# A change to a kernel

A Trainium2 kernel in Tile. Each change is traced through the code before it is run; then its result is given, and at the end why.

## The inputs

From the reference program:

~~~python
D_MODEL = 1024
BATCH = 1
SEQ = 256
DEPTH = 2
GRID_W = 64
CTX_LEN = 256
CHUNK = 128
A_GROUP_DIM = 128
A_GROUPS = D_MODEL // A_GROUP_DIM
D_A = A_GROUPS * A_GROUP_DIM
R_HEADS = 4
R_QK_DIM = D_MODEL // 8
R_V_DIM = D_MODEL // 4
D_RQK = R_HEADS * R_QK_DIM
D_RV = R_HEADS * R_V_DIM
D_IN = 2 * D_A + 2 * D_RQK + 2 * D_RV + 2 * D_MODEL
KV_START = 2 * D_A + D_RQK
KV_END = KV_START + D_RQK + D_RV
ROPE_BASE = 10000.0
MOE_GROUPS = 4
EXPERTS_PER_GROUP = 8
N_EXPERTS = MOE_GROUPS * EXPERTS_PER_GROUP
TOP_K = 2
EXPERT_FF = D_MODEL // 2
MOE_BLOCK = 128
EPS = 1e-6
kernel_name = 'hybrid_sgu_retention_hmoe_dit'
_drawn_inputs = setup_inputs
def setup_inputs(seed: int = 0) -> dict:
    key = jax.random.key(seed)
    ks = jax.random.split(key, 24)
    f32 = jnp.float32
    d = D_MODEL
    def nrm(k, shape, s):
        return jax.random.normal(k, shape, f32) * s
    base_logit = jnp.log(2.0 ** (5.0 + jnp.arange(R_HEADS, dtype=f32)) - 1.0)
    return {
        'x': nrm(ks[0], (BATCH, SEQ, d), 1.0),
        'c': nrm(ks[1], (BATCH, d), 1.0),
        'ctx': nrm(ks[2], (BATCH, CTX_LEN, d), 1.0),
        'c_ctx': nrm(ks[3], (d,), 1.0),
        'w_ada': nrm(ks[4], (DEPTH, d, 6 * d), 0.5 * d ** -0.5),
        'b_ada': nrm(ks[5], (DEPTH, 6 * d), 0.02),
        'g_mix': 1.0 + nrm(ks[6], (DEPTH, d), 0.02),
        'g_ffn': 1.0 + nrm(ks[7], (DEPTH, d), 0.02),
        'w_in': nrm(ks[8], (DEPTH, d, D_IN), d ** -0.5),
        'w_s': nrm(ks[9], (DEPTH, A_GROUPS, CHUNK, CHUNK), CHUNK ** -0.5),
        'b_s': 1.0 + nrm(ks[10], (DEPTH, A_GROUPS, CHUNK), 0.02),
        'g_sgu': 1.0 + nrm(ks[11], (DEPTH, D_A), 0.02),
        'decay_logit': base_logit + nrm(ks[12], (DEPTH, 2, R_HEADS), 0.1),
        'w_pa': nrm(ks[13], (DEPTH, D_A, d), D_A ** -0.5),
        'w_pb': nrm(ks[14], (DEPTH, D_RV, d), D_RV ** -0.5),
        'w_out': nrm(ks[15], (DEPTH, d, d), d ** -0.5),
        'w_group': nrm(ks[16], (DEPTH, d, MOE_GROUPS), d ** -0.5),
        'b_group': nrm(ks[17], (DEPTH, MOE_GROUPS), 0.01),
        'w_erouter': nrm(ks[18], (DEPTH, d, N_EXPERTS), d ** -0.5),
        'b_erouter': nrm(ks[19], (DEPTH, N_EXPERTS), 0.01),
        'w1': nrm(ks[20], (DEPTH, N_EXPERTS, d, EXPERT_FF), d ** -0.5),
        'w3': nrm(ks[21], (DEPTH, N_EXPERTS, d, EXPERT_FF), d ** -0.5),
        'w2': nrm(ks[22], (DEPTH, N_EXPERTS, EXPERT_FF, d), EXPERT_FF ** -0.5),
        'g_final': 1.0 + nrm(ks[23], (d,), 0.02),
    }
def setup_inputs(seed=0):
    import zlib
    import numpy as np
    out = dict(_drawn_inputs(seed))
    spreads = {}
    factors = {'g_mix': 4.774,
     'g_ffn': 3.173,
     'b_s': 5.356,
     'g_sgu': 8.0,
     'b_group': 8.0,
     'b_erouter': 6.847,
     'g_final': 2.905}
    for name, (base, spread) in spreads.items():
        noise = np.random.default_rng([zlib.crc32(name.encode()), seed]).standard_normal(out[name].shape)
        drawn = base * np.exp(spread * noise) if base else spread * noise
        out[name] = jnp.asarray(drawn.astype(out[name].dtype))
    for name, factor in factors.items():
        out[name] = (out[name] * factor).astype(out[name].dtype)
    return out
~~~

## The kernel

This version passes the check below. Parts that the changes do not touch are left out, as marked.

~~~python
import math
from contextlib import ExitStack
import numpy as np
import concourse.bass as bass
import concourse.tile as tile
from concourse import mybir
from concourse.masks import make_identity
from concourse._compat import with_exitstack
F32 = mybir.dt.float32
F32R = mybir.dt.float32r
BF16 = mybir.dt.bfloat16
I32 = mybir.dt.int32
# ... lines 13 to 17 left out
P = 128
D = 1024
KD = D // P
NX = 256
NTOK = 512
HEADS = 4
# ... lines 24 to 30 stand in the diff
FF = 512
CAP = 64
NBLK = EXPERTS + 16
# ... lines 34 to 40 stand in the diff
    ctx: ExitStack,
    tc: tile.TileContext,
# ... lines 43 to 45 left out
):
    nc = tc.nc
    depth = w_in.shape[0]
    V, S, G, T = nc.vector, nc.scalar, nc.gpsimd, nc.tensor
    const = ctx.enter_context(tc.tile_pool(name="const", bufs=1))
# ... lines 51 to 53 left out
    t2 = ctx.enter_context(tc.tile_pool(name="t2", bufs=9))
    sm = ctx.enter_context(tc.tile_pool(name="sm", bufs=1))
    ps = ctx.enter_context(tc.tile_pool(name="ps", bufs=8, space=PSUM))
    dr = ctx.enter_context(tc.tile_pool(name="dr", bufs=1, space=DRAM))
    ctx.enter_context(tc.manual_schedule(engines={mybir.EngineType.PE, mybir.EngineType.SP}))
# ... lines 59 to 62 left out
    def bank():
        return ps.tile([P, 512], F32, tag="mm", name=nm("mm"))
    def t2t(shape=(P, 512), dt=F32):
        return t2.tile(list(shape), dt, tag="t2", name=nm("t2"))
    def a4t(shape=(P, D), dt=F32):
        return a4.tile(list(shape), dt, tag="a4", name=nm("a4"))
    def u4t(shape=(P, D), dt=F32):
        return u4.tile(list(shape), dt, tag="u4", name=nm("u4"))
    def small(shape, dt=F32, tag=None, bufs=2):
        return sm.tile(list(shape), dt, tag=tag, name=nm(tag), bufs=bufs)
# ... lines 73 to 80 left out
    for i, src in enumerate((g_mix, g_sgu)):
# ... lines 82 to 85 left out
        src = x_d[0, t * P:(t + 1) * P] if t < 2 else ctx_d[0, (t - 2) * P:(t - 1) * P]
        nc.sync.dma_start(xt, src)
        xs.append(xt)
    ident = const.tile([P, P], F32, name="ident")
    make_identity(nc, ident)
    iota = const.tile([P, P], F32, name="iota")
    G.iota(iota, pattern=[[1, P]], base=0, channel_multiplier=0, allow_small_or_imprecise_dtypes=True)
    dist = const.tile([P, 2, NX], BF16, name="dist")
    G.iota(dist, pattern=[[-P, 2], [1, NX]], base=0, channel_multiplier=-1, allow_small_or_imprecise_dtypes=True)
    upper = const.tile([P, P], BF16, name="upper")
    V.tensor_scalar(out=upper, in0=dist[:, 0, 0:P], scalar1=0.0, scalar2=None, op0=ALU.is_gt)
# ... lines 97 to 101 left out
    ada_d = [dr.tile([2, 6 * D], F32, name=f"ada{l}") for l in range(depth)]
    dec = const.tile([P, 16], F32, name="dec")
    ENG3 = {mybir.EngineType.DVE, mybir.EngineType.Activation, mybir.EngineType.Pool}
    start = ExitStack()
    start.enter_context(tc.manual_schedule(engines=ENG3))
# ... lines 107 to 121 left out
        V.tensor_scalar(out=ax, in0=dec, scalar1=-1.0, scalar2=None, op0=ALU.mult)
        V.tensor_tensor(out=ax, in0=ax, in1=dec, op=ALU.min)
        yy = small([P, 16], tag="lgy", bufs=1)
        S.activation(yy, ax, AF.Exp)
        V.tensor_scalar(out=ax, in0=yy, scalar1=2.0, scalar2=None, op0=ALU.add)
        V.reciprocal(ax, ax)
        V.tensor_tensor(out=yy, in0=yy, in1=ax, op=ALU.mult)
        V.tensor_tensor(out=ax, in0=yy, in1=yy, op=ALU.mult)
# ... lines 130 to 134 left out
        V.tensor_tensor(out=acc, in0=acc, in1=yy, op=ALU.mult)
        V.tensor_scalar(out=ax, in0=dec, scalar1=0.0, scalar2=None, op0=ALU.min)
        V.scalar_tensor_tensor(out=lgf, in0=acc, scalar=-2.0, in1=ax, op0=ALU.mult, op1=ALU.add)
        V.tensor_scalar(out=lgs[:, 0], in0=lg[:, :, 1], scalar1=-1.0, scalar2=None, op0=ALU.mult)
        V.tensor_scalar(out=lgs[:, 1], in0=lg[:, :, 0], scalar1=float(NX), scalar2=None, op0=ALU.mult)
        V.tensor_scalar(out=lgs[:, 2], in0=lg[:, :, 1], scalar1=float(NX), scalar2=None, op0=ALU.mult)
    def rsqrt(dst, src):
        n = src.shape[-1]
        G.tensor_tensor(out=dst, in0=src, in1=mhalf[:, 0:n], op=ALU.pow)
    def rms_of(ss):
        V.tensor_scalar(out=ss, in0=ss, scalar1=1.0 / D, scalar2=EPS, op0=ALU.mult, op1=ALU.add)
# ... lines 146 to 151 left out
        S.activation(junk, xt, AF.Square, accum_out=ss)
# ... lines 153 to 158 left out
        V.tensor_tensor(out=lo, in0=rv, in1=hi.bitcast(F32), op=ALU.subtract)
        return hi, lo
    background = []
    deferred = []
# ... lines 163 to 169 stand in the diff
            deferred.pop(0)[1]()
    def defer(n, fn):
        deferred.append((ticks[0] + n, fn))
        deferred.sort(key=lambda d: d[0])
    def flush():
        while deferred:
            deferred.pop(0)[1]()
    def piece(src, c0, kh):
        raw = wp.tile([P, 4, 256], F32, tag="raw", name=nm("raw"))
        nc.sync.dma_start(raw, src[kh * 512:(kh + 1) * 512, c0:c0 + 256].rearrange("(k p) n -> p k n", p=P))
        return split_w(raw)
    def piece_qk(l, h, kh):
        raw = wp.tile([P, 4, 2, P], F32, tag="raw", name=nm("raw"))
        for i, c0 in enumerate((Q0, K0)):
            nc.sync.dma_start(raw[:, :, i], w_in[l, kh * 512:(kh + 1) * 512, c0 + h * DK:c0 + (h + 1) * DK].rearrange("(k p) n -> p k n", p=P))
        hi, lo = split_w(raw, (P, 8, 2, 64), raw.rearrange("p k i (f e) -> p (k i) e f", e=2))
        return (hi.rearrange("p (k i) e f -> p k (i e f)", i=2), lo.rearrange("p (k i) e f -> p k (i e f)", i=2))
    def mm3(out, sh, sl, mh, ml, first, last):
# ... lines 188 to 197 stand in the diff
                    i = mm3(o[:, 0:t1 - t0], wt[0][:, k, f * P:(f + 1) * P], wt[1][:, k, f * P:(f + 1) * P],
# ... lines 199 to 208 stand in the diff
                    i = mm3(o, ah[:, t0:t0 + P], al[:, t0:t0 + P],
                            wt[0][:, k], wt[1][:, k], kh == 0 and k == 0, kh == 1 and k == 3)
            tick()
        return os_, i
    def split_act(dst_hi, dst_lo, src, eng=None):
        S.activation(dst_hi, src, AF.Copy)
        (eng or G).tensor_tensor(out=dst_lo, in0=src, in1=dst_hi.bitcast(F32), op=ALU.subtract)
    def ada_steps(l, v, done, alloc=None, first=False):
# ... lines 217 to 242 left out
    def ada_cols(l, v, r, at=None):
# ... lines 244 to 247 left out
        ov = o[:, 0:256].rearrange("p (b j i) -> p b j i", b=2, j=4)
# ... lines 249 to 253 left out
    def ada_rows(l, v, r):
# ... lines 255 to 257 left out
        if v == 4:
            g = t2t((P, 256))
            G.memset(g, 0.0)
            for i in range(2):
                G.dma_start(g[i:P:32, :], g_ffn[l].rearrange("(j n) -> j n", j=4))
            V.scalar_tensor_tensor(out=r, in0=r, scalar=1.0, in1=g, op0=ALU.add, op1=ALU.mult)
# ... lines 264 to 270 stand in the diff
            o = bank()
            for k in range(KD):
# ... lines 273 to 278 left out
    def load_router(l):
        nc.sync.dma_start(wr[l][:, :, 32:36], w_group[l].rearrange("(k p) n -> p k n", p=P))
        nc.sync.dma_start(wr[l][:, :, 0:32], w_erouter[l].rearrange("(k p) n -> p k n", p=P))
        for i in range(2):
            nc.sync.dma_start(rc[l][:, i, 32:36], b_group[l].partition_broadcast(P))
            nc.sync.dma_start(rc[l][:, i, 0:32], b_erouter[l].partition_broadcast(P))
    def load_gating(l):
        wsT = u4t((P, 8, P))
        wsr = u4t((P, 8, P))
        bsb = u4t((P, 8, P))
        q = nc.gpsimd if l else nc.sync
        q.dma_start(wsr, w_s[l].rearrange("g p q -> p g q"))
        q.dma_start(bsb, b_s[l].rearrange("g p -> (g p)").partition_broadcast(P).rearrange("q (g p) -> q g p", g=8))
        def turn():
            for hh in range(2):
                o = bank()
                for g in range(4):
                    T.transpose(o[:, g * P:(g + 1) * P], wsr[:, hh * 4 + g], ident)
                V.tensor_copy(wsT[:, hh * 4:hh * 4 + 4], o.rearrange("p (g q) -> p g q", g=4))
        return wsT, bsb, turn
    for l in range(depth):
        last = l == depth - 1
        nt = 2 if last else 4
        nq = nt * P
        ns = nt // 2
# ... lines 304 to 310 stand in the diff
                rs = rms_scale(xs[t])
                xx = u4t() if l and t < 2 else xs[t]
# ... lines 313 to 333 left out
        if not last:
            xx = normed(range(4))
# ... lines 336 to 344 stand in the diff
                    hk = u4t((P, 2, NTOK), F32R)
                    hx.append((hk[:, 0], hk[:, 1]))
# ... lines 347 to 350 left out
            gating = load_gating(0)
            defer(2, gating[2])
# ... lines 353 to 359 stand in the diff
                for k in range(KD):
                    if k % 2 == 0:
                        hk = u4t((P, 2, 2, NX), F32R)
# ... lines 363 to 370 stand in the diff
                    modulated(0, xi, *hx[k], k)
            hc = pairs()
# ... lines 373 to 377 left out
        fj = [(f, hx, 0, nq) for f in range(2)]
        tj = [(hx, t * P) for t in range(nt)]
        kvj = tj + [(hc, t * P) for t in range(2)] if last else tj
        qkj = fj + [(1, hc, 0, NX)] if last else fj
        units = []
        def pump(n):
            for _ in range(n):
                j = len(units)
                if j == EXPERTS * 12:
# ... lines 387 to 400 stand in the diff
                nc.sync.dma_start(tl, src)
# ... lines 402 to 413 stand in the diff
                V.bn_stats(stats[:, t, pc], dst)
        mv = small([P, 4, 2], tag="vmv", bufs=1)
# ... lines 416 to 418 left out
        V.tensor_scalar(out=vr[:, 0:nt], in0=mv[:, 0:nt, 1], scalar1=EPS, scalar2=None, op0=ALU.add)
# ... lines 420 to 423 left out
        def act_tiles():
            r = []
            per = NTOK // nq
            for k in range(KD):
                if k % per == 0:
                    tl = u4t((P, per, 2, nq), F32R)
                r.append((tl[:, k % per, 0], tl[:, k % per, 1]))
# ... lines 431 to 437 stand in the diff
                S.activation(gu[:, 0:nq], os_[gg][:, 0:nq], AF.Gelu_apprx_tanh)
                gus.append(gu)
            def gate_u(pc=pc, gus=gus):
                for gg in range(2):
# ... lines 442 to 450 left out
                    V.tensor_tensor(out=y[:, 0:nq], in0=y[:, 0:nq], in1=gus[gg][:, 0:nq], op=ALU.mult)
                    split_act(yT[g][0], yT[g][1], y[:, 0:nq])
# ... lines 453 to 465 stand in the diff
                m = mgt[:, len(mg) % (1024 // nq)]
                V.tensor_tensor(out=m, in0=os_[f][:, 0:nq], in1=sg[f][:, 0:nq], op=ALU.mult)
                mg.append(m)
        yT = act_tiles()
        for h in range(HEADS):
# ... lines 471 to 475 left out
            S.activation(dself, dself, AF.Exp)
# ... lines 477 to 483 stand in the diff
                o = os_[i]
                r = t2t()
# ... lines 486 to 527 left out
            def back(h=h, yb=yb):
                for f in range(2):
                    o = bank()
                    for t in range(nt):
                        T.transpose(o[:, t * P:(t + 1) * P], yb[:, t, f * P:(f + 1) * P], ident)
# ... lines 533 to 550 stand in the diff
                if len(sgb) * nq % 1024 == 0:
                    sgt = u4t((P, 1024 // nq, nq))
                s = sgt[:, len(sgb) % (1024 // nq)]
                S.activation(s, os_[f][:, 0:nq], AF.Sigmoid)
# ... lines 555 to 568 stand in the diff
            if l == 0:
                rt = u4t()
# ... lines 571 to 574 left out
        h2 = [u4t() for _ in range(nt)]
        lo = small([P, 4, 40], tag="lo", bufs=1)
        V.memset(lo[:, :, 36:40], LOW)
        lr = small([P, 4, 36], tag="lr", bufs=1)
        oh = small([P, 4, 2, EXPERTS], tag="oh", bufs=1)
        ohs = small([P, 4, EXPERTS], BF16, tag="ohs", bufs=1)
# ... lines 581 to 599 stand in the diff
                for f in range(2):
                    T.transpose(o[:, (2 * j + f) * P:(2 * j + f + 1) * P], h2[t][:, pc * 256 + f * P:pc * 256 + (f + 1) * P], ident)
            r = t2t()
            n = 2 * len(ts) * P
            S.activation(r[:, 0:n], o[:, 0:n], AF.Copy)
            return r
        def logits(pc, ts, r, o):
            for j, t in enumerate(ts):
                for f in range(2):
                    T.matmul(o[:, t * 36:(t + 1) * 36], lhsT=r[:, (2 * j + f) * P:(2 * j + f + 1) * P], rhs=wr[l][:, 2 * pc + f],
# ... lines 610 to 680 stand in the diff
        V.tensor_tensor(out=lo[:, 0:nt, 0:36].rearrange("p (s t) e -> p s t e", t=2), in0=lrv.rearrange("p (s t) e -> p s t e", t=2),
                        in1=rc[l][:, 0:ns, None, :].to_broadcast([P, ns, 2, 36]), op=ALU.add)
# ... lines 683 to 693 left out
        V.tensor_tensor(out=goh[:, 0:nt], in0=iota[:, None, 0:GROUPS].to_broadcast([P, nt, GROUPS]),
                        in1=gf[:, 0:nt].to_broadcast([P, nt, GROUPS]), op=ALU.is_equal)
        V.tensor_scalar(out=goh[:, 0:nt], in0=goh[:, 0:nt], scalar1=-LOW, scalar2=LOW, op0=ALU.mult, op1=ALU.add)
        ein = small([P, 4, EXPERTS], tag="ein", bufs=1)
        V.tensor_tensor(out=ein[:, 0:nt].rearrange("p t (g e) -> p t g e", g=GROUPS),
                        in0=lo[:, 0:nt, 0:32].rearrange("p t (g e) -> p t g e", g=GROUPS),
                        in1=goh[:, 0:nt, :, None].to_broadcast([P, nt, GROUPS, PER_GROUP]), op=ALU.add)
# ... lines 701 to 705 left out
        V.tensor_tensor(out=oh[:, 0:nt].rearrange("p t j e -> p (t j) e"),
                        in0=iota[:, None, 0:EXPERTS].to_broadcast([P, 2 * nt, EXPERTS]),
                        in1=ef[:, 0:nt].rearrange("p t j -> p (t j)")[:, :, None].to_broadcast([P, 2 * nt, EXPERTS]), op=ALU.is_equal)
        V.tensor_tensor(out=ohs[:, 0:nt], in0=oh[:, 0:nt, 0], in1=oh[:, 0:nt, 1], op=ALU.add)
# ... lines 710 to 726 left out
        V.tensor_reduce(out=pos[:, 0:W], in_=selv, axis=X, op=ALU.add)
        isov = small([P, 8], tag="isov", bufs=1)
        V.tensor_scalar(out=isov[:, 0:W], in0=pos[:, 0:W], scalar1=float(CAP), scalar2=None, op0=ALU.is_ge)
        slot = small([P, 8], tag="slot", bufs=1)
        V.scalar_tensor_tensor(out=slot[:, 0:W], in0=efv, scalar=float(CAP), in1=pos[:, 0:W], op0=ALU.mult, op1=ALU.add)
        V.scalar_tensor_tensor(out=slot[:, 0:W], in0=isov[:, 0:W], scalar=65536.0, in1=slot[:, 0:W], op0=ALU.mult, op1=ALU.add)
# ... lines 733 to 794 stand in the diff
            for n in range(2):
                src, w = o[n * 64:(n + 1) * 64, :], sw[n * 64:(n + 1) * 64, e2:e2 + 1]
                dh, dl = yh[e2 * 64:(e2 + 1) * 64, n], yl[e2 * 64:(e2 + 1) * 64, n]
                S.activation(dh, src, AF.Copy, scale=w)
                V.scalar_tensor_tensor(out=dl, in0=src, scalar=w, in1=dh.bitcast(F32), op0=ALU.mult, op1=ALU.subtract)
        def collect(pt, yh, yl, n, eng):
            for t in range(nt):
                for hh in range(2):
                    hs = slice(hh * 512, (hh + 1) * 512)
                    o = bank()
                    T.matmul(o, lhsT=pt[0:n, t * P:(t + 1) * P], rhs=yh[0:n, hh], start=True, stop=False)
                    T.matmul(o, lhsT=pt[0:n, t * P:(t + 1) * P], rhs=yl[0:n, hh], start=False, stop=True)
                    y = t2t()
# ... lines 808 to 817 stand in the diff
        ge = small([P, GROUPS], tag="ge", bufs=1)
# ... lines 819 to 822 left out
        V.tensor_tensor(out=dex[:, 0:nt], in0=em[:, 0:nt, 1:2], in1=em[:, 0:nt, 0:1], op=ALU.subtract)
        S.activation(dex[:, 0:nt], dex[:, 0:nt], AF.Exp)
        den = small([P, 4, 1], tag="den", bufs=1)
        V.tensor_scalar(out=den[:, 0:nt], in0=dex[:, 0:nt], scalar1=1.0, scalar2=None, op0=ALU.add)
        V.reciprocal(den[:, 0:nt], den[:, 0:nt])
        V.tensor_tensor(out=wgt[:, 0:nt, 0:1], in0=den[:, 0:nt], in1=gs[:, 0:nt], op=ALU.mult)
        V.tensor_tensor(out=wgt[:, 0:nt, 1:2], in0=wgt[:, 0:nt, 0:1], in1=dex[:, 0:nt], op=ALU.mult)
        wm = small([P, 4, EXPERTS], tag="wm", bufs=1)
        wt_ = t2t((P, 4, EXPERTS))
        for j in range(2):
# ... lines 833 to 839 stand in the diff
        V.tensor_scalar(out=ov, in0=cn, scalar1=float(CAP), scalar2=None, op0=ALU.is_gt)
# ... lines 841 to 845 left out
        V.tensor_tensor_scan(out=oe, data0=ov, data1=zero, initial=0.0, op0=ALU.add, op1=ALU.add)
        os2 = small([P, EXPERTS], tag="os2", bufs=1)
        V.tensor_tensor(out=os2, in0=oe, in1=ov, op=ALU.subtract)
        ost = small([P, 8], tag="ostart", bufs=1)
        V.tensor_tensor(out=selv, in0=ohv, in1=os2[:, None, :].to_broadcast([P, W, EXPERTS]), op=ALU.mult)
        V.tensor_reduce(out=ost[:, 0:W], in_=selv, axis=X, op=ALU.add)
# ... lines 852 to 865 left out
        for i in range(16):
            cmp_ = small([P, EXPERTS], tag="cmp")
            V.tensor_scalar(out=cmp_, in0=oe, scalar1=float(i), scalar2=None, op0=ALU.is_le)
# ... lines 869 to 908 stand in the diff
        with tc.If(nov > 0):
            with tc.For_i(0, nov, 1):
# ... lines 911 to 922 left out
                pm = places(base, CAP)
# ... lines 924 to 926 left out
                wo = t2t((P, 4, EXPERTS))
# ... lines 928 to 936 stand in the diff
                    src = wd[l, bass.ds(ev, 1)]
                    src = src.rearrange("o (k p) f -> p (o k) f", p=P) if m == KD else src.rearrange("o (s p) n -> p (o s) n", p=P)
                    q = m // 4
                    tls = []
                    for i in range(4):
                        tl = u4t((P, q, 1024 // q))
                        nc.sync.dma_start(tl, src[:, i * q:(i + 1) * q])
# ... lines 944 to 953 stand in the diff
                for n in range(2):
                    hs = slice(n * 512, (n + 1) * 512)
# ... lines 956 to 969 left out
def kernel(**inputs):
# ... lines 971 to 974 left out
    for name in _INS + ['rotary']:
        a = _rotary_table() if name == 'rotary' else np.ascontiguousarray(inputs[name])
        arrays[f"in_{name}_dram"] = a
        args.append(nc.dram_tensor(f"in_{name}_dram", a.shape, mybir.dt.from_np(a.dtype), kind="ExternalInput").ap())
    args.append(nc.dram_tensor("out_0_dram", (1, NX, D), F32, kind="ExternalOutput").ap())
# ... lines 980 to 983 left out
~~~

## The check

Each version is built for the chip and then run in the instruction-level simulator with its race detector on. The run must end, and the outputs must be finite and agree with the reference within bounds. A version can fail by a data race, a semaphore race, a deadlock, NaN or inf, wrong values, a read of memory that it has not written, or a refusal by the build. The simulator fills memory that was never written with NaN and refuses most reads of bytes that still belong to an earlier tile. Tile gives a tile its slot at its first write; tiles of one tag take their slots in the order in which the code first writes them, while other ready work may be reordered; a deadlock over slots is found when the kernel is built.

## Change 1, to the kernel above

~~~diff
--- before.py
+++ after.py
@@ -24,7 +24,6 @@
 DK = 128
 DV = 256
 GRID_W = 64
-EARLY = 24
 EXPERTS = 32
 GROUPS = 4
 PER_GROUP = 8
@@ -34,7 +33,7 @@
 EPS = 1e-6
 U0, VA0, Q0, K0, V0, GR0, GA0, GB0 = 0, 1024, 2048, 2560, 3072, 4096, 5120, 6144
 LOW = -3.0e38
-PRE = (((0, 0, 0, 0), (0, 2, 2, 2), (0, 2, 4), 15, 12), ((0, 2, 2, 2), (2, 3, 3, 2), (1, 2, 2), 12, 21))
+PRE = (((0, 0, 0, 3), (0, 2, 2, 2), (0, 2, 4), 17, 12), ((0, 2, 3, 4), (2, 3, 3, 2), (1, 2, 2), 12, 21))
 RING = (29, 33)
 @with_exitstack
 def hybrid_kernel(
@@ -163,7 +162,7 @@
     ticks = [0]
     def tick():
         ticks[0] += 1
-        for _ in range(2 if ticks[0] <= EARLY // 2 else 1):
+        for _ in range(3 if ticks[0] % 4 == 0 else 2):
             if background:
                 background.pop(0)()
         while deferred and deferred[0][0] <= ticks[0]:
@@ -188,10 +187,17 @@
         T.matmul(out, lhsT=sh, rhs=mh, start=first, stop=False)
         T.matmul(out, lhsT=sh, rhs=ml, start=False, stop=False)
         return T.matmul(out, lhsT=sl, rhs=mh, start=False, stop=last)
-    def feat_major(pieces, jobs):
+    coming, ready = [], []
+    def fill(n):
+        while len(ready) < n and coming:
+            ready.append(coming.pop(0)())
+    def take():
+        fill(3)
+        return ready.pop(0)
+    def feat_major(jobs):
         os_ = [bank() for _ in jobs]
         for kh in range(2):
-            wt = pieces(kh)
+            wt = take()
             for o, (f, act, t0, t1) in zip(os_, jobs):
                 for k in range(4):
                     ah, al = act[kh * 4 + k]
@@ -199,10 +205,10 @@
                             ah[:, t0:t1], al[:, t0:t1], kh == 0 and k == 0, kh == 1 and k == 3)
             tick()
         return os_, i
-    def tok_major(pieces, jobs):
+    def tok_major(jobs):
         os_ = [bank()[:, 0:256] for _ in jobs]
         for kh in range(2):
-            wt = pieces(kh)
+            wt = take()
             for o, (act, t0) in zip(os_, jobs):
                 for k in range(4):
                     ah, al = act[kh * 4 + k]
@@ -264,7 +270,7 @@
         for i in range(1 if l == depth - 1 else 2):
             G.dma_start(ada_d[l][i, v * D:(v + 1) * D].rearrange("(j n) -> j n", j=4), r[i:P:32, :])
     for l, v in [(0, v) for v in range(2, 6)] + [(l, v) for l in range(1, depth) for v in range(6)]:
-        background += ada_steps(l, v, ada_cols if v < 2 else ada_rows, u4t if len(background) < EARLY else None)
+        background += ada_steps(l, v, ada_cols if v < 2 else ada_rows, u4t)
     rc = [const.tile([P, 2, 36], F32, name=f"rc{l}") for l in range(depth)]
     def router_const(l):
         for i in range(1 if l == depth - 1 else 2):
@@ -304,7 +310,28 @@
         mod = mods[l]
         if l == 0:
             steps = [st_ for v in (0, 1) for st_ in ada_steps(0, v, ada_cols, u4t, True)]
-        pre = []
+        ms = {}
+        def mod_slices(pc):
+            r = []
+            for i in range(ns):
+                tl = t2t((P, 2, 256))
+                nc.sync.dma_start(tl, ada_d[l][i].rearrange("(v n) -> v n", v=6)[2:5:2, pc * 256:(pc + 1) * 256].partition_broadcast(P))
+                r.append(tl)
+            return r
+        def out_piece(pc, kh):
+            r = piece(w_out[l], pc * 256, kh)
+            if kh:
+                ms[pc] = mod_slices(pc)
+            return r
+        for kh, src, cols in ([(kh, w_in, c0 + pc * 256) for c0 in (VA0, U0) for pc in range(4) for kh in range(2)]
+                              + [(kh, w, c0 + pc * 256) for pc in range(4) for w, c0 in ((w_in, GA0), (w_pa, 0)) for kh in range(2)]):
+            coming.append(lambda kh=kh, src=src, cols=cols: piece(src[l], cols, kh))
+        for h in range(HEADS):
+            coming += [lambda kh=kh, h=h: piece_qk(l, h, kh) for kh in range(2)]
+            coming += [lambda kh=kh, c=c: piece(w_in[l], c, kh) for c in (V0 + h * DV, GR0 + h * DV) for kh in range(2)]
+        coming += [lambda kh=kh, c=c: piece(w_in[l], GB0 + c * 256, kh) for c in range(4) for kh in range(2)]
+        coming += [lambda kh=kh, c=c: piece(w_pb[l], c * 256, kh) for c in range(4) for kh in range(2)]
+        coming += [lambda kh=kh, c=c: out_piece(c, kh) for c in range(4) for kh in range(2)]
         def normed(ts):
             r = []
             for t in ts:
@@ -336,9 +363,9 @@
             xi = [turned_in(xx[0:2]), turned_in(xx[2:4])]
             for st_ in steps[:-1]:
                 st_()
-            pre.append(piece(w_in[0], VA0, 0))
+            fill(1)
             steps[-1]()
-            pre.append(piece(w_in[0], VA0, 1))
+            fill(2)
             hx = []
             for kh in range(2):
                 for k in range(kh * 4, kh * 4 + 4):
@@ -353,7 +380,7 @@
             defer(6, load_small)
             defer(10, log_decay)
             for ll in range(depth):
-                defer(5 + 2 * ll, lambda ll=ll: load_router(ll))
+                defer(3 + 2 * ll, lambda ll=ll: load_router(ll))
         else:
             def pairs():
                 r = []
@@ -363,8 +390,7 @@
                     r.append((hk[:, k % 2, 0], hk[:, k % 2, 1]))
                 return r
             with tc.manual_schedule(engines=ENG3):
-                pre.append(piece(w_in[l], VA0, 0))
-                pre.append(piece(w_in[l], VA0, 1))
+                fill(3)
                 xi = turned_in(normed(range(2)))
                 hx = pairs()
                 for k in range(KD):
@@ -387,14 +413,16 @@
                     return
                 e, i = divmod(j, 12)
                 c = i % 4
-                jr = j % RING[l]
-                if PRE[l][4] <= jr < PRE[l][4] + 9 and j < EXPERTS * 12 - 12:
+                jr = (j - 3) % RING[l]
+                if j < 3:
+                    tl = a4t((P, 2, 512))
+                elif PRE[l][4] <= jr < PRE[l][4] + 9 and j < EXPERTS * 12 - 12:
                     tag = ("raw", "whi", "wlo")[jr % 3]
                     tl = wp.tile([P, 2, 512], F32, tag=tag, name=nm(tag))
                 else:
                     tl = u4t((P, 2, 512))
                 if i < 8:
-                    src = (w1, w3)[i // 4][l, e].rearrange("(k p) f -> p k f", p=P)[:, 2 * c:2 * c + 2]
+                    src = (w1, w3)[i % 2][l, e].rearrange("(k p) f -> p k f", p=P)[:, i // 2 * 2:i // 2 * 2 + 2]
                 else:
                     src = w2[l, e].rearrange("(s p) n -> p s n", p=P)[:, c]
                     tl = tl.rearrange("p a b -> p (a b)")
@@ -402,12 +430,12 @@
                 units.append(tl)
         def expert_weights(e):
             u = units[12 * e:12 * e + 12]
-            return [lambda k: u[k // 2][:, k % 2], lambda k: u[4 + k // 2][:, k % 2], lambda s: u[8 + s]]
+            return [lambda k: u[k // 2 * 2][:, k % 2], lambda k: u[k // 2 * 2 + 1][:, k % 2], lambda s: u[8 + s]]
         wsT, bsb = gating[0:2]
         va = [u4t() for _ in range(nt)]
         stats = small([P, 4, 4, 6], tag="vstats", bufs=1)
         for pc in range(4):
-            os_, _ = tok_major(lambda kh: pre.pop(0) if pre else piece(w_in[l], VA0 + pc * 256, kh), tj)
+            os_, _ = tok_major(tj)
             for t in range(nt):
                 dst = va[t][:, pc * 256:(pc + 1) * 256]
                 S.activation(dst, os_[t], AF.Gelu_apprx_tanh)
@@ -431,7 +459,7 @@
             return r
         yT = act_tiles()
         for pc in range(4):
-            os_, _ = feat_major(lambda kh: piece(w_in[l], U0 + pc * 256, kh), fj)
+            os_, _ = feat_major(fj)
             gus = []
             for gg in range(2):
                 gu = t2t()
@@ -453,13 +481,13 @@
             defer(1, gate_u)
         mg = []
         for pc in range(4):
-            os_, _ = feat_major(lambda kh: piece(w_in[l], GA0 + pc * 256, kh), fj)
+            os_, _ = feat_major(fj)
             sg = []
             for f in range(2):
                 s = t2t()
                 S.activation(s[:, 0:nq], os_[f][:, 0:nq], AF.Sigmoid)
                 sg.append(s)
-            os_, _ = feat_major(lambda kh: piece(w_pa[l], pc * 256, kh), [(f, yT, 0, nq) for f in range(2)])
+            os_, _ = feat_major([(f, yT, 0, nq) for f in range(2)])
             for f in range(2):
                 if len(mg) * nq % 1024 == 0:
                     mgt = u4t((P, 1024 // nq, nq))
@@ -477,7 +505,7 @@
             S.activation(dcross, dist, AF.Exp, scale=lf, bias=lgs[:, 1, l, h:h + 1])
             S.activation(tmp, dist, AF.Exp, scale=lgs[:, 0, l, h:h + 1], bias=lgs[:, 2, l, h:h + 1])
             G.tensor_tensor(out=dcross, in0=dcross, in1=tmp, op=ALU.add)
-            os_, _ = feat_major(lambda kh: piece_qk(l, h, kh), qkj)
+            os_, _ = feat_major(qkj)
             qk = []
             for i in range(2):
                 n = nq if i == 0 else NTOK
@@ -533,18 +561,18 @@
                     split_act(yT[2 * h + f][0], yT[2 * h + f][1], o[:, 0:nq], V)
             defer(1, scores)
             pump(PRE[l][0][h])
-            os_, _ = tok_major(lambda kh: piece(w_in[l], V0 + h * DV, kh), kvj)
+            os_, _ = tok_major(kvj)
             for t in range(4):
                 V.tensor_copy(v[:, t], os_[t])
             defer(1, values)
-            os_, _ = tok_major(lambda kh: piece(w_in[l], GR0 + h * DV, kh), tj)
+            os_, _ = tok_major(tj)
             for t in range(nt):
                 S.activation(gr[:, t], os_[t], AF.Silu)
                 G.tensor_tensor(out=yb[:, t], in0=yb[:, t], in1=gr[:, t], op=ALU.mult)
             defer(2, back)
         sgb = []
         for pc in range(4):
-            os_, gate_a_ = feat_major(lambda kh: piece(w_in[l], GB0 + pc * 256, kh), fj)
+            os_, gate_a_ = feat_major(fj)
             if pc == 0:
                 gate_a = gate_a_
             for f in range(2):
@@ -555,14 +583,18 @@
                 sgb.append(s)
             pump(PRE[l][1][pc])
         mT = act_tiles()
+        flush()
+        routing = ExitStack()
+        routing.enter_context(tc.manual_schedule(engines=ENG3))
         for pc in range(4):
-            os_, gate_b = feat_major(lambda kh: piece(w_pb[l], pc * 256, kh), [(f, yT, 0, nq) for f in range(2)])
+            os_, gate_b = feat_major([(f, yT, 0, nq) for f in range(2)])
+            m = [t2t() for _ in range(2)]
             for f in range(2):
-                m = t2t()
-                V.tensor_tensor(out=m[:, 0:nq], in0=os_[f][:, 0:nq], in1=sgb[pc * 2 + f], op=ALU.mult)
-                G.tensor_tensor(out=m[:, 0:nq], in0=m[:, 0:nq], in1=mg[pc * 2 + f], op=ALU.add)
-                split_act(mT[pc * 2 + f][0], mT[pc * 2 + f][1], m[:, 0:nq], V)
-        flush()
+                V.tensor_tensor(out=m[f][:, 0:nq], in0=os_[f][:, 0:nq], in1=sgb[pc * 2 + f], op=ALU.mult)
+            for f in range(2):
+                V.tensor_tensor(out=m[f][:, 0:nq], in0=m[f][:, 0:nq], in1=mg[pc * 2 + f], op=ALU.add)
+            for f in range(2):
+                split_act(mT[pc * 2 + f][0], mT[pc * 2 + f][1], m[f][:, 0:nq], V)
         X = mybir.AxisListType.X
         res = []
         for t in range(nt):
@@ -581,19 +613,16 @@
         ef = small([P, 4, 2], tag="ef", bufs=1)
         wgt = small([P, 4, 2], tag="wgt", bufs=1)
         ssq = small([P, 4, 4], tag="ssq", bufs=1)
-        def mod_slices(pc):
-            r = []
-            for i in range(ns):
-                tl = t2t((P, 2, 256))
-                nc.sync.dma_start(tl, ada_d[l][i].rearrange("(v n) -> v n", v=6)[2:5:2, pc * 256:(pc + 1) * 256].partition_broadcast(P))
-                r.append(tl)
-            return r
-        def residual(pc, t, o, ms):
+        def residual(pc, ts, os_, ms):
             cs = slice(pc * 256, (pc + 1) * 256)
-            V.tensor_tensor(out=o, in0=o, in1=ms[t // 2][:, 0], op=ALU.mult)
-            V.tensor_tensor(out=res[t][:, cs], in0=res[t][:, cs], in1=o, op=ALU.add)
-            (G if pc < 3 else V).tensor_tensor(out=h2[t][:, cs], in0=res[t][:, cs], in1=ms[t // 2][:, 1], op=ALU.mult)
-            S.activation(o, res[t][:, cs], AF.Square, accum_out=ssq[:, t, pc:pc + 1])
+            for t, o in zip(ts, os_):
+                V.tensor_tensor(out=o, in0=o, in1=ms[t // 2][:, 0], op=ALU.mult)
+            for t, o in zip(ts, os_):
+                V.tensor_tensor(out=res[t][:, cs], in0=res[t][:, cs], in1=o, op=ALU.add)
+            for t, o in zip(ts, os_):
+                (G if pc < 3 else V).tensor_tensor(out=h2[t][:, cs], in0=res[t][:, cs], in1=ms[t // 2][:, 1], op=ALU.mult)
+            for t, o in zip(ts, os_):
+                S.activation(o, res[t][:, cs], AF.Square, accum_out=ssq[:, t, pc:pc + 1])
         def turned(pc, ts):
             o = bank()
             for j, t in enumerate(ts):
@@ -610,71 +639,67 @@
                              start=(f == 0), stop=(f == 1))
         def route_piece(pc):
             rs_ = [turned(pc, (2 * i, 2 * i + 1)) for i in range(ns)]
-            o = bank()
-            for i in range(ns):
-                logits(pc, (2 * i, 2 * i + 1), rs_[i], o)
-            ov, lv = o[:, 0:nt * 36], lr[:, 0:nt].rearrange("p t e -> p (t e)")
-            if pc == 0:
-                V.tensor_copy(lv, ov)
-            else:
-                V.tensor_tensor(out=lv, in0=lv, in1=ov, op=ALU.add)
-        def out_piece(pc, kh):
-            r = piece(w_out[l], pc * 256, kh)
-            if kh:
-                ms[:] = mod_slices(pc)
-            return r
-        ms = []
+            def rest():
+                o = bank()
+                for i in range(ns):
+                    logits(pc, (2 * i, 2 * i + 1), rs_[i], o)
+                ov, lv = o[:, 0:nt * 36], lr[:, 0:nt].rearrange("p t e -> p (t e)")
+                if pc == 0:
+                    V.tensor_copy(lv, ov)
+                else:
+                    V.tensor_tensor(out=lv, in0=lv, in1=ov, op=ALU.add)
+            return rest
         for pc in range(3):
-            os_, _ = tok_major(lambda kh: out_piece(pc, kh), [(mT, t * P) for t in range(nt)])
-            for t in range(nt):
-                residual(pc, t, os_[t], ms)
+            os_, _ = tok_major([(mT, t * P) for t in range(nt)])
+            residual(pc, range(nt), os_, ms[pc])
             if pc < 2:
                 pump(PRE[l][2][pc])
-            defer(1, lambda pc=pc: route_piece(pc))
-        wts = [out_piece(3, kh) for kh in range(2)]
+            if pc < 2:
+                defer(1, lambda pc=pc: defer(1, route_piece(pc)))
+        wts = [take() for _ in range(2)]
         sh2 = []
         for i in range(ns):
             tl = u4t()
             nc.sync.dma_start(tl, ada_d[l][i, 3 * D:4 * D].partition_broadcast(P))
             sh2.append(tl)
         pump(PRE[l][2][2])
-        routing = ExitStack()
-        routing.enter_context(tc.manual_schedule(engines=ENG3))
         def out_tile(t):
             o = bank()
             for k in range(KD):
                 ah, al = mT[k]
                 i = mm3(o[:, 0:256], ah[:, t * P:(t + 1) * P], al[:, t * P:(t + 1) * P],
                         wts[k // 4][0][:, k % 4], wts[k // 4][1][:, k % 4], k == 0, k == KD - 1)
-            residual(3, t, o[:, 0:256], ms)
+            residual(3, [t], [o[:, 0:256]], ms[3])
             return i
-        lob = None
-        for op in ("o0 o1 r o2 p0 o3 p1 p2 p3" if nt == 4 else "o0 r o1 p0 p1").split():
+        def final(t):
+            V.tensor_reduce(out=rs4[:, t:t + 1], in_=ssq[:, t], axis=X, op=ALU.add)
+            V.tensor_scalar(out=rs4[:, t:t + 1], in0=rs4[:, t:t + 1], scalar1=1.0 / D, scalar2=EPS, op0=ALU.mult, op1=ALU.add)
+            rsqrt(rs4[:, t:t + 1], rs4[:, t:t + 1])
+            S.activation(h2[t], h2[t], AF.Copy, scale=rs4[:, t:t + 1])
+            G.tensor_tensor(out=h2[t], in0=h2[t], in1=sh2[t // 2], op=ALU.add)
+        rs4 = small([P, 4], tag="rs4", bufs=1)
+        lob = bank()
+        tr = {}
+        flush()
+        for op in ("o0 r o1 R t0 o2 l0 t1 o3 l1 t2 l2 t3 l3" if nt == 4 else "o0 r t0 o1 R l0 t1 l1").split():
             if op == "r":
-                route_piece(2)
-                deferred.clear()
-                continue
-            t = int(op[1])
-            if op[0] == "o":
-                gate_c = out_tile(t)
+                rest = route_piece(2)
+            elif op == "R":
+                rest()
+            elif op[0] == "o":
+                gate_c = out_tile(int(op[1]))
+            elif op[0] == "t":
+                t = int(op[1])
+                tr[t] = turned(3, (t,))
+                final(t)
             else:
-                r = turned(3, (t,))
-                if lob is None:
-                    lob = bank()
-                logits(3, (t,), r, lob)
+                logits(3, (int(op[1]),), tr[int(op[1])], lob)
         pump(PRE[l][3])
         g2 = []
         for i in range(ns):
             tl = u4t()
             nc.sync.dma_start(tl, ada_d[l][i, 5 * D:6 * D].partition_broadcast(P))
             g2.append(tl)
-        rs4 = small([P, 4], tag="rs4", bufs=1)
-        V.tensor_reduce(out=rs4[:, 0:nt], in_=ssq[:, 0:nt], axis=X, op=ALU.add)
-        V.tensor_scalar(out=rs4[:, 0:nt], in0=rs4[:, 0:nt], scalar1=1.0 / D, scalar2=EPS, op0=ALU.mult, op1=ALU.add)
-        rsqrt(rs4[:, 0:nt], rs4[:, 0:nt])
-        for t in range(nt):
-            S.activation(h2[t], h2[t], AF.Copy, scale=rs4[:, t:t + 1])
-            G.tensor_tensor(out=h2[t], in0=h2[t], in1=sh2[t // 2], op=ALU.add)
         lrv = lr[:, 0:nt]
         V.tensor_tensor(out=lrv, in0=lrv, in1=lob[:, 0:nt * 36].rearrange("p (t e) -> p t e", e=36), op=ALU.add)
         V.tensor_tensor(out=lrv, in0=lrv, in1=rs4[:, 0:nt, None].to_broadcast([P, nt, 36]), op=ALU.mult)
@@ -733,62 +758,64 @@
         def place(base, n, dst):
             for t in range(nt):
                 V.tensor_scalar(out=dst[:, t, 0:n], in0=iota[:, 0:n], scalar1=base[:, 2 * t:2 * t + 1], scalar2=None, op0=ALU.is_equal)
-                V.scalar_tensor_tensor(out=dst[:, t, 0:n], in0=iota[:, 0:n], scalar=base[:, 2 * t + 1:2 * t + 2], in1=dst[:, t, 0:n],
+                V.scalar_tensor_tensor(out=dst[:, t, 0:n], in0=iota[:, 0:n], scalar=base[:, 2 * t + 1:2 * t + 2], in1=dst[:, t, 0:n].bitcast(F32),
                                        op0=ALU.is_equal, op1=ALU.add)
-        def dispatch(pm, n, xg, hh):
-            o = bank()
-            for k in range(4):
+        def dispatch(pm, n, xg, hh, o=None, ks=range(4)):
+            o = o or bank()
+            for k in ks:
                 for t in range(nt):
-                    T.matmul(o[:, k * n:(k + 1) * n], lhsT=h2[t][:, (hh * 4 + k) * P:(hh * 4 + k + 1) * P], rhs=pm[:, t, 0:n],
+                    T.matmul(o[:, k * n:(k + 1) * n], lhsT=h2[t][:, (hh * 4 + k) * P:(hh * 4 + k + 1) * P], rhs=pm[:, t, 0:n].bitcast(F32),
                              start=(t == 0), stop=(t == nt - 1))
-            V.tensor_copy(xg[:, hh * 4:hh * 4 + 4, 0:n], o[:, 0:4 * n].rearrange("p (k n) -> p k n", k=4))
+            if ks[-1] == 3:
+                S.activation(xg[:, hh * 4:hh * 4 + 4, 0:n], o[:, 0:4 * n].rearrange("p (k n) -> p k n", k=4), AF.Copy)
+            return o
         def places(base, n):
-            pm = t2t((P, 4, P))
+            pm = t2t((P, 4, P), F32R)
             place(base, n, pm)
             return pm
         def pair_places(pr):
             base = small([P, 8], tag="base")
             V.tensor_scalar(out=base[:, 0:W], in0=slot[:, 0:W], scalar1=-128.0 * pr, scalar2=None, op0=ALU.add)
             return places(base, P)
-        def combine_parts(pm, n, wcol):
+        def combine_parts(pm, n, w):
             o = bank()
             for t in range(nt):
-                T.transpose(o[0:n, t * P:(t + 1) * P], pm[:, t, 0:n], ident)
+                T.transpose(o[0:n, t * P:(t + 1) * P], pm[:, t, 0:n].bitcast(F32), ident)
             pt = t2t((P, NTOK), F32R)
             S.activation(pt[0:n, 0:nq], o[0:n, 0:nq], AF.Copy)
             m = n // CAP
             o = bank()
             for t in range(nt):
-                T.matmul(o[0:n, 0:m], lhsT=pm[:, t, 0:n], rhs=wcol(t), start=(t == 0), stop=(t == nt - 1))
+                T.matmul(o[0:n, 0:2 * m], lhsT=pm[:, t, 0:n], rhs=w(t), start=(t == 0), stop=(t == nt - 1))
             sw = small([P, 2], tag="sw", bufs=3)
             for e2 in range(m):
                 for n2 in range(2):
-                    V.tensor_copy(sw[n2 * 64:(n2 + 1) * 64, e2:e2 + 1], o[e2 * 64:(e2 + 1) * 64, e2:e2 + 1])
+                    V.tensor_reduce(out=sw[n2 * 64:(n2 + 1) * 64, e2:e2 + 1], in_=o[e2 * 64:(e2 + 1) * 64, 2 * e2:2 * e2 + 2], axis=X, op=ALU.add)
             return pt, sw
-        def expert(xg, s0, wa, wb, wc, between=(None, None)):
-            hs = []
-            for w in (wa, wb):
-                o = bank()
-                for k in range(KD):
-                    for f in range(2):
-                        T.matmul(o[f * 64:(f + 1) * 64, 0:256], lhsT=xg[:, k, s0:s0 + 64], rhs=w(k)[:, f * 256:(f + 1) * 256],
-                                 start=(k == 0), stop=(k == KD - 1), tile_position=(0, 64 * f))
-                hs.append(o)
-                if between[len(hs) - 1]:
-                    between[len(hs) - 1]()
-            hh = t2t((P, 256))
-            S.activation(hh, hs[0][:, 0:256], AF.Silu)
-            V.tensor_tensor(out=hh, in0=hs[1][:, 0:256], in1=hh, op=ALU.mult)
+        def expert(xg, s0, wa, wb, wc, mid=None, after_in=None, after_turn=None):
             o = bank()
-            for c_ in range(2):
-                T.transpose(o[:, c_ * P:(c_ + 1) * P], hh[:, c_ * P:(c_ + 1) * P], ident)
-            hTt = t2t((P, 2, P))
-            V.tensor_copy(hTt, o[:, 0:256].rearrange("p (c n) -> p c n", c=2))
+            for k in range(KD):
+                if k == KD // 2 and mid:
+                    mid()
+                for h, w in ((0, wb), (1, wa)):
+                    T.matmul(o[h * 64:(h + 1) * 64, :], lhsT=xg[:, k, s0:s0 + 64], rhs=w(k), start=(k == 0), stop=(k == KD - 1),
+                             tile_position=(0, 64 * h))
+            hh = t2t()
+            S.activation(hh[0:64], o[64:128, :], AF.Silu)
+            V.tensor_tensor(out=hh[0:64], in0=o[0:64, :], in1=hh[0:64], op=ALU.mult)
+            if after_in:
+                after_in()
             o = bank()
             for s in range(4):
-                f, c_ = s // 2, s % 2
+                T.transpose(o[:, s * 64:(s + 1) * 64], hh[0:64, s * P:(s + 1) * P], ident[0:64, 0:64])
+            hTt = t2t((P, 4, 64))
+            V.tensor_copy(hTt, o[:, 0:256].rearrange("p (s n) -> p s n", s=4))
+            if after_turn:
+                after_turn()
+            o = bank()
+            for s in range(4):
                 for n in range(2):
-                    T.matmul(o[n * 64:(n + 1) * 64, :], lhsT=hTt[:, c_, f * 64:(f + 1) * 64], rhs=wc(s)[:, n * 512:(n + 1) * 512],
+                    T.matmul(o[n * 64:(n + 1) * 64, :], lhsT=hTt[:, s], rhs=wc(s)[:, n * 512:(n + 1) * 512],
                              start=(s == 0), stop=(s == 3), tile_position=(0, 64 * n))
             return o
         def weighted(o, e2, sw, yh, yl):
@@ -808,10 +835,8 @@
                     V.tensor_tensor(out=y, in0=o, in1=g2[t // 2][:, hs], op=ALU.mult)
                     eng(t).tensor_tensor(out=res[t][:, hs], in0=res[t][:, hs], in1=y, op=ALU.add)
         pm = pair_places(0)
-        xg = [a4t((P, KD, P)) for _ in range(2)]
-        for hh in range(2):
-            dispatch(pm, P, xg[0], hh)
-        routing.close()
+        xg = [a4t((P, KD, P)), None]
+        dispatch(pm, P, xg[0], 0)
         negm = small([P, 4, 1], tag="negm", bufs=1)
         V.tensor_scalar(out=negm[:, 0:nt], in0=gm[:, 0:nt, 0:1], scalar1=-1.0, scalar2=None, op0=ALU.mult)
         gs = small([P, 4, 1], tag="gs", bufs=1)
@@ -833,7 +858,11 @@
             V.tensor_tensor(out=(wt_ if j else wm)[:, 0:nt], in0=oh[:, 0:nt, j],
                             in1=wgt[:, 0:nt, j:j + 1].to_broadcast([P, nt, EXPERTS]), op=ALU.mult)
         V.tensor_tensor(out=wm[:, 0:nt], in0=wm[:, 0:nt], in1=wt_[:, 0:nt], op=ALU.add)
-        parts = combine_parts(pm, P, lambda t: wm[:, t, 0:2])
+        wml = small([P, 4, EXPERTS, 2], F32R, tag="wml", bufs=1)
+        S.activation(wml[:, 0:nt, :, 0], wm[:, 0:nt], AF.Copy)
+        V.tensor_tensor(out=wml[:, 0:nt, :, 1], in0=wm[:, 0:nt], in1=wml[:, 0:nt, :, 0].bitcast(F32), op=ALU.subtract)
+        def weights_of(pr):
+            return lambda t: wml[:, t, 2 * pr:2 * pr + 2].rearrange("p e s -> p (e s)")
         cn = small([P, EXPERTS], tag="cn", bufs=1)
         V.tensor_copy(cn, pc_[:, 0:EXPERTS])
         ov = small([P, EXPERTS], tag="ov", bufs=1)
@@ -869,40 +898,48 @@
             V.tensor_reduce(out=bend[:, i:i + 1], in_=cmp_, axis=X, op=ALU.add)
         novi = small([P, 1], I32, tag="novi", bufs=1)
         V.tensor_copy(novi, oe[:, EXPERTS - 1:EXPERTS])
-        todo = None
-        for pr in range(EXPERTS // 2):
-            yh, yl = a4t((P, 2, 512), F32R), a4t((P, 2, 512), F32R)
-            xn = xg[(pr + 1) % 2]
+        routing.close()
+        todo, parts, pms = None, [None] * 17, [pm] + [None] * 16
+        def places_next(pr):
+            pms[pr] = pair_places(pr)
+            if xg[pr % 2] is None:
+                xg[pr % 2] = a4t((P, KD, P))
+        for e in range(EXPERTS):
+            pr, e2 = divmod(e, 2)
             more = pr + 1 < EXPERTS // 2
-            def first(todo=todo):
-                if todo:
+            half = []
+            def mid(pr=pr):
+                dispatch(pms[0], P, xg[0], 1)
+            def after_in(pr=pr, e2=e2, half=half, todo=todo, more=more):
+                if e2 == 0 and todo:
                     collect(*todo, P, lambda t: G)
-            def second(pr=pr, xn=xn):
-                nxt.append(pair_places(pr + 1))
-                dispatch(nxt[0], P, xn, 0)
-            def third(pr=pr, xn=xn):
-                dispatch(nxt[0], P, xn, 1)
-                nxt.append(combine_parts(nxt[0], P, lambda t: wm[:, t, 2 * pr + 2:2 * pr + 4]))
-                if not last and pr == EXPERTS // 2 - 2:
+                if e2 == 0 and pr == 0:
+                    parts[0] = combine_parts(pms[0], P, weights_of(0))
+                if more:
+                    if e2 == 0:
+                        places_next(pr + 1)
+                    else:
+                        parts[pr + 1] = combine_parts(pms[pr + 1], P, weights_of(pr + 1))
+                    half.append(dispatch(pms[pr + 1], P, xg[(pr + 1) % 2], e2, None, range(2)))
+            def after_turn(pr=pr, e2=e2, half=half, more=more):
+                if more:
+                    dispatch(pms[pr + 1], P, xg[(pr + 1) % 2], e2, half[0], range(2, 4))
+                if not last and e == EXPERTS - 3:
                     gating[2]()
-            nxt = []
-            for e2 in range(2):
-                e = 2 * pr + e2
-                pump(12 * (e + 3) - len(units))
-                fs = expert_weights(e)
-                units[12 * e:12 * e + 12] = [None] * 12
-                if e == EXPERTS - 8 and not last:
-                    gating = load_gating(l + 1)
-                between = (None, third if more else None) if e2 else (first, second if more else None)
-                o = expert(xg[pr % 2], e2 * 64, fs[0], fs[1], fs[2], between)
-                weighted(o, e2, parts[1], yh, yl)
-            todo = (parts[0], yh, yl)
-            if more:
-                parts = nxt[1]
+            pump(12 * (e + 3) - len(units))
+            fs = expert_weights(e)
+            units[12 * e:12 * e + 12] = [None] * 12
+            if e == EXPERTS - 8 and not last:
+                gating = load_gating(l + 1)
+            o = expert(xg[pr % 2], e2 * 64, *fs, mid if e == 0 else None, after_in, after_turn)
+            if e2 == 0:
+                yh, yl = a4t((P, 2, 512), F32R), a4t((P, 2, 512), F32R)
+            weighted(o, e2, parts[pr][1], yh, yl)
+            if e2:
+                todo = (parts[pr][0], yh, yl)
         if last:
             gfin = u4t()
             nc.sync.dma_start(gfin, g_final.partition_broadcast(P))
-        collect(*todo, P, lambda t: V if t % 2 == 0 else G)
         nov = nc.values_load(novi[0:1, 0:1], min_val=0, max_val=16)
         cntr = small([P, 1], tag="cntr", bufs=1)
         V.memset(cntr, 0.0)
@@ -928,9 +965,12 @@
                 we = small([P, 1, EXPERTS], tag="we", bufs=1)
                 V.tensor_scalar(out=we[:, 0], in0=iota[:, 0:EXPERTS], scalar1=cur[:, 0:1], scalar2=None, op0=ALU.is_equal)
                 V.tensor_tensor(out=wo[:, 0:nt], in0=wm[:, 0:nt], in1=we.to_broadcast([P, nt, EXPERTS]), op=ALU.mult)
-                wc_ = small([P, 4, 1], tag="wcol", bufs=1)
-                V.tensor_reduce(out=wc_[:, 0:nt, 0], in_=wo[:, 0:nt], axis=X, op=ALU.add)
-                po, so = combine_parts(pm, CAP, lambda t: wc_[:, t])
+                wc_ = small([P, 4], tag="wcol", bufs=1)
+                V.tensor_reduce(out=wc_[:, 0:nt], in_=wo[:, 0:nt], axis=X, op=ALU.add)
+                wcl = small([P, 4, 2], F32R, tag="wcl", bufs=1)
+                S.activation(wcl[:, 0:nt, 0], wc_[:, 0:nt], AF.Copy)
+                V.tensor_tensor(out=wcl[:, 0:nt, 1], in0=wc_[:, 0:nt], in1=wcl[:, 0:nt, 0].bitcast(F32), op=ALU.subtract)
+                po, so = combine_parts(pm, CAP, lambda t: wcl[:, t])
                 ev = nc.values_load(cure[0:1, 0:1], engines=(mybir.EngineType.SP,), min_val=0, max_val=EXPERTS - 1)
                 fs = []
                 for wd, m in ((w1, KD), (w3, KD), (w2, 4)):
@@ -944,10 +984,11 @@
                         tls.append(tl)
                     fs.append(lambda k, tls=tls, q=q: tls[k // q][:, k % q])
                 o = expert(xo, 0, fs[0], fs[1], fs[2])
-                yh, yl = a4t((P, 2, 512), F32R), a4t((P, 2, 512), F32R)
-                weighted(o, 0, so, yh, yl)
-                collect(po, yh, yl, CAP, lambda t: V)
+                yo = [u4t((P, 2, 512), F32R) for _ in range(2)]
+                weighted(o, 0, so, *yo)
+                collect(po, *yo, CAP, lambda t: V)
                 V.tensor_scalar(out=cntr, in0=cntr, scalar1=1.0, scalar2=None, op0=ALU.add)
+        collect(*todo, P, lambda t: V if t % 2 == 0 else G)
         if last:
             for t in range(nt):
                 rs = rms_scale(res[t])
~~~

### Trace

1. The hunks in order.
 - `EARLY` goes; `PRE` changes; `tick` pops 2 or 3 background steps.
 - A `coming`/`ready` queue replaces the `pieces` lambdas (tags raw, whi, wlo). `ada_steps` always gets `u4t`.
 - Per-layer `ms`, `mod_slices`, `out_piece` are defined early. `load_router` is deferred by 3 and 5. `fill` replaces `pre`.
 - `pump`: units 0 to 2 go to a4, the ring shifts by 3, and w1/w3 interleave.
 - `routing` opens before `w_pb`; `residual` is batched; `route_piece` is in two parts; `final(t)` is per tile; the op order is new.
 - `places` gives F32R; `dispatch` can be split; `combine_parts` takes hi/lo columns; `expert` uses one bank for both products; the expert loop has new hooks.
 - Overflow: `wcl`, `yo` in u4; the last `collect` comes after the loop.

2. Does the queue order match the takes? Loaded: VA 8, U 8, then per pc GA 2 and pa 2; per head qk 2, V 2, GR 2; GB 8, pb 8, out 8. Takes: `tok_major(tj)` ×4, `feat_major(fj)` ×4, GA and pa alternating, heads qk/V/GR, GB, pb, three out pieces by `tok_major`, and `wts = [take() for _ in range(2)]`. Both total 80. `kh`, `h`, `c`, `src`, `cols` are bound or evaluated at creation. `l` is late, but the queue is empty before `l` advances. The order agrees.

3. Can the prefetch exhaust wp? At take n, `fill(3)` makes pieces n, n+1, n+2 ready; the matmuls of n-1 are already in the code, except at the last of the two takes for `wts`, where no piece is left to make. So three hi/lo pairs are live. The buffer count is in left-out lines. The pump's nine wp units over three tags imply three each, which suffices.

4. Are the v=2 and v=4 rows written before `mod_slices` reads `ada_d`? In layer 0, `out_piece(0, 1)` runs at take pb(3,1), after 8+8+16+24+8+7 = 71 ticks. Openings to pop by then: 142+17 = 159, so all 80 background steps are popped. The old code had 24+60 = 84 openings by its first out piece, so all 80 steps too, and that passed with v=2 and v=4 read there. In both versions all the background steps are issued before the read, so the write precedes.

5. Pump indices. Layer 0 pumps 3, then 6, 6, 17: 3, 9, 15, 32. The wp range is (j-3) in 12..20, so j = 15..23, first reached in `pump(PRE[l][3])`, after all pieces are taken. Layer 1: 9, 19, 24, 36; wp is j = 24..32, again only the last pump. u4 units before the loop: 32-3-9 = 20 and 36-3-9 = 24, the same as RING 29 and 33 less nine. With res 4, h2 4, g2 2 the layer-0 figure is 30, the ring's own steady figure. Unit content: i=0..7 gives w1/w3 alternating at rows 0,0,2,2,4,4,6,6; `u[k // 2 * 2]` at k=5 is unit 4, rows 4..5, correct; w3 is one above.

6. Does a4 hold the three units? They live from the heads until expert 0, whose code reads them before `xg[1]` is first written. At `dispatch(pm, P, xg[0], 0)` four a4 tiles are live. `xg[1]` is first written at `after_turn` of e=0, after the input matmuls. Then xg two, yh/yl two. Which head buffers use a4 is left out, so that part stays open.

7. `routing` makes five engines follow code order. A cycle then needs more live tiles than slots at a first write. t2 at the out pieces: ms[pc] 2, ms[pc+1] 2, two `r`: six of nine. PSUM: the new `os_` 4, with the old four released by `residual` already issued; two transposes and one logits bank follow. Op loop: `lob` plus short-lived banks. No surplus.

8. Does `final(t)` scale h2 before an unscaled read? "r" transposes columns 512..767 of every tile before "t0"; columns 768.. are transposed by `turned(3, (t,))` just ahead of `final(t)`. Pieces 0 and 1: the outer `defer(1)` fires at the next tick, `rest` one tick later; piece 1 finishes in pc=2's second tick. `rs4[:, t]` needs ssq pieces 0..3 of t, and o_t precedes t_t in both strings. The logits receive all four pieces before `lrv` is scaled.

9. `expert`: h=0 writes partitions 0..63 with wb, h=1 writes 64..127 with wa, 512 fp32 columns, one bank. As the Trainium skill's PSUM page states, groups in different quadrants of a bank are independent, so both starts are safe. Silu takes `o[64:128]`, the product takes `o[0:64]` with hh in SBUF: one PSUM input. The transposes give [128, 64] four times, 256 columns; hTt chunk s meets `wc(s)`. Correct.

10. Split `dispatch`: k=0,1 finish in `after_in`, k=2,3 in `after_turn` in the same bank. A later start clears bits, not data (the same page), and groups 0 and 1 are complete. The evacuation occurs only at `ks[-1] == 3`. For xg[0], half 1 comes in `mid` at k=4, before its first reader. `o or bank()` relies on a tile being true; its class is not printed.

11. `combine_parts`: pm and wml are both F32R and written as such; 0/1 is exact; output columns 2m = 4 or 2. `tensor_reduce` adds hi and lo of column e2, fp32 out, rows e2*64. `parts[0]` is set at e=0 before `weighted`; `parts[pr+1]` at e2=1, from `pms[pr+1]` made at e2=0. `todo=todo` binds the preceding pair. `after_turn` reads `e` late but is called within its iteration; `gating[2]` at e=29 follows the load at e=24. sw holds at most two live of three. t2: pm, three pt, hh, hTt, y = seven of nine.

12. Overflow: the last pt, yh, yl stay live across the loop; `yo` moves to u4, where the expert units are all consumed. `wcl` is written in both columns before use. The last `collect` precedes `rms_scale`, and addition order does not matter beyond rounding. Growth in sm is about 1 KiB; the total cannot be formed.

13. Weighing: no ordering, indexing or legality fault appears. The riskiest new access is the a4 tile of `if j < 3:`, live across the heads, against unprinted a4 users; its release is closed by expert 0's reads. Next is the `mod_slices` prefetch, closed by the background steps already issued. The forecast is a pass; a slot deadlock at build is the main alternative.

Verdict before the run: it passes the check (chance of passing: 75 in 100).

### Result

The version deadlocked.

~~~text
DeadlockException: Deadlock detected!
Tile cntr_3242_16336 (needed by I-16337, InstMemset from kernel.py::945) is waiting for a slot of tag 'cntr' of pool 'sm' (bufs=1); all of that tag's slots are held by cntr_1763_9278.
Tile t2_1770_9305 (needed by I-9280, BassTileConditionalBlock from kernel.py::946) is waiting for a slot of tag 't2' of pool 't2' (bufs=9); only 1 of that tag's slots is held (by t2_1726_9072), but this control-flow block can't start until as many are free as its body uses.
If the tiles on a line above must be live at the same time, raise bufs= for their tag or give some of them another tag.
  line 1021, in kernel: with tile.TileContext(nc) as tc:
~~~

## Trying a fix

The t2 line belongs to layer 0's `with tc.If(nov > 0):` block: one slot is held, by t2_1726, and the block cannot start. From the code, the held tile is `pt` of `parts[15]`, written at e = 29. The change moved the last `collect(*todo, ...)`, its only remaining reader, behind the block. The body asks for pm, `wo`, `pt`, `hh`, `hTt` and eight `y`, thirteen t2 tiles for a tag of nine, so likely all nine must be free. Eight are: block and collect wait for each other. The cntr line is the consequence: layer 1's memset waits for the tile that this block uses. With `bufs=9` and this body's thirteen t2 tiles, a repair must leave no t2 tile live across the block. Collecting before it also frees the last `yh` and `yl`; another tag for `pt` would leave those a4 tiles held.

~~~diff
--- before.py
+++ after.py
@@ -941,4 +941,5 @@
             gfin = u4t()
             nc.sync.dma_start(gfin, g_final.partition_broadcast(P))
+        collect(*todo, P, lambda t: V if t % 2 == 0 else G)
         nov = nc.values_load(novi[0:1, 0:1], min_val=0, max_val=16)
         cntr = small([P, 1], tag="cntr", bufs=1)
@@ -989,5 +990,4 @@
                 collect(po, *yo, CAP, lambda t: V)
                 V.tensor_scalar(out=cntr, in0=cntr, scalar1=1.0, scalar2=None, op0=ALU.add)
-        collect(*todo, P, lambda t: V if t % 2 == 0 else G)
         if last:
             for t in range(nt):
~~~

With the last collect in front, `pt`, `yh` and `yl` are all read before the block, so all nine t2 slots can come free, as in the passing kernel. The line adds no tile, and `res` receives the same sums. `yo` stays in u4, where fourteen body tiles meet no live expert units. What remains is a fault that this one hid: a slot count in layer 1, whose a4 and t2 users are partly left out, or wrong values. A pass is likelier. Chance of passing: 82 in 100.

The patched version passed the check.

The run confirms that the build completes and the check passes with the last `collect` ahead of the block; the patched version was not run on a chip. No message names the code line of t2_1726, but the moved line reads only one t2 tile written before it, the last `pt`, so the pass fits that reading. The patch cures the fault for the check, because no `pt` is held across the block. It gives up the change's placing of that `collect` after the overflow loop. Giving the last `pt` a tag outside t2 would also take it off the t2 count, but `yh` and `yl` would still be held in a4.

## Why change 1 failed

The rule comes from the message: a control-flow block can't start until as many slots of a tag are free as its body uses. The slots count for the block as a whole, so a body with more first writes than the tag has slots can ask for all of them, though few of its tiles are live at once. Here one of nine slots was held and the block could not start, so its body asked for all nine. In the kernel before the change, the last `collect` stood before `nov = nc.values_load(...)`, so no `pt` had to outlive the block.

On a chip. The build stops while the instructions are being ordered, so no program exists and nothing reaches a chip.

The trace in hindsight. Step 12 went wrong. It wrote "the last pt, yh, yl stay live across the loop" and went on to u4, `wcl` and rounding without asking which pool `pt` occupies or what the body needs from it. A pass needed one held slot to leave the body room, and the step did not check that. The move of `yo` from a4 to u4 was a sign that tiles held across the block cost its body slots; `pt` had no such move.

Step 7's "No surplus" stopped at the op loop and never treated the conditional block as a unit.

Step 11 counted "three pt"; at most two are live, since `todo` is collected at e2 = 0 before `parts[pr + 1]` is made at e2 = 1.

Step 5's pump indices hold.

Step 13 named a slot deadlock as the alternative, but pointed at a4, not t2. The patched version changes nothing but the place of the last `collect`.

To carry over. When a change leaves a tile that the body does not use live across a Tile control-flow block, for example by moving its last reader from before the block to after it, take the held slots off that tag's `bufs` and compare the rest with the tiles of that tag that the body uses. A body with more first writes than slots can demand the whole tag, so that one tile held across it that the body does not use stops the build.
